# A change to a kernel

A Trainium2 kernel in raw Bass. Each change is traced through the code before it is run; then its result is given, and at the end why.

## The inputs

From the reference program:

~~~python
D_MODEL = 1024
BATCH = 1
SEQ = 1024
DEPTH = 1
MEM_LEN = 256
ROPE_THETA = 10000.0
MAX_POS_OFFSET = 1024
RET_HEADS = 4
RET_DK = 64
RET_DV = 64
RET_CHUNK = 128
RET_W = RET_HEADS * RET_DV
SGU_GROUPS = 4
SGU_DIM = 64
SGU_CHUNK = 128
SGU_W = SGU_GROUPS * SGU_DIM
MLA_HEADS = 8
MLA_Q_RANK = 256
MLA_KV_RANK = 128
MLA_NOPE = 64
MLA_ROPE = 32
MLA_V = 64
MLA_W = MLA_HEADS * MLA_V
ATTN_BLOCK = 128
D_MIX = RET_W + SGU_W + MLA_W
IN_COLS = 4 * RET_W + 2 * SGU_W + MLA_Q_RANK + MLA_KV_RANK + MLA_ROPE
XA_HEADS = 4
XA_DIM = 128
XA_W = XA_HEADS * XA_DIM
N_EXPERTS = 16
N_GROUPS = 4
EXPERTS_PER_GROUP = N_EXPERTS // N_GROUPS
TOP_K = 2
D_EXPERT = 256
DEEPNORM_ALPHA = (2 * DEPTH) ** 0.25
DEEPNORM_BETA = (8 * DEPTH) ** -0.25
LN_EPS = 1e-5
kernel_name = 'hybrid_retention_sgu_mla_moe'
~~~

The reference program's inputs, by name, type and shape:

~~~text
x: float32 [1, 1024, 1024]
mem: float32 [1, 256, 1024]
positions: int32 [1, 1024]
w_in: float32 [1, 1024, 1952]
w_out: float32 [1, 1024, 1024]
sgu_ln_g: float32 [1, 256]
sgu_ln_b: float32 [1, 256]
sgu_w: float32 [1, 4, 128, 128]
sgu_b: float32 [1, 4, 128]
mla_q_norm_g: float32 [1, 256]
mla_w_uq: float32 [1, 256, 768]
mla_kv_norm_g: float32 [1, 128]
mla_w_ukv: float32 [1, 128, 1024]
xa_wq: float32 [1, 1024, 512]
xa_wk: float32 [1, 1024, 512]
xa_wv: float32 [1, 1024, 512]
xa_wo: float32 [1, 512, 1024]
ln_mix_g: float32 [1, 1024]
ln_mix_b: float32 [1, 1024]
ln_xa_g: float32 [1, 1024]
ln_xa_b: float32 [1, 1024]
ln_moe_g: float32 [1, 1024]
ln_moe_b: float32 [1, 1024]
router_w: float32 [1024, 16]
router_bias: float32 [16]
expert_w_gate: float32 [1, 16, 1024, 256]
expert_w_up: float32 [1, 16, 1024, 256]
expert_w_down: float32 [1, 16, 256, 1024]
~~~

## The kernel

This version passes the check below. Parts that the changes do not touch are left out, as marked.

~~~python
import math
import concourse.bass as bass
import numpy as np
from concourse import mybir
f32 = mybir.dt.float32
f32r = mybir.dt.float32r
i32 = mybir.dt.int32
bf16 = mybir.dt.bfloat16
ACT = mybir.ActivationFunctionType
ALU = mybir.AluOpType
AX = mybir.AxisListType
P = 128
S, D = 1024, 1024
NT = S // P
KD = D // P
# ... lines 16 to 21 left out
MQ = NOPE + ROPE
QR, KVR = 256, 128
# ... lines 24 to 39 left out
CHUNK_W = [2 * RW, 2 * RW, 2 * SW, QR + KVR + ROPE]
# ... lines 41 to 74 left out
def project(nc, k):
    at, A = k.at, k.dram
    RAWX, RAWW = 4, 8
    xhi = at("xhi", 73, [P, KD, S], f32r)
    xlo = at("xlo", 105, [P, KD, S], f32r)
    whi = at("whi", 137, [P, KD, 512], f32r)
    wlo = at("wlo", 153, [P, KD, 512], f32r)
    xraw = at("xraw", 169, [P, RAWX, S])
    wraw = at("wraw", 185, [P, RAWW, 512])
    ta = at("rope_a", 201, [P, 512])
    tb = at("rope_b", 203, [P, 512])
    ang = at("ang", 12, [P, NT, NF])
    turns = at("turns", 14, [P, NT, NF])
    posi = at("posi", 205, [P, NT], i32)
    posf = at("posf", 205.125, [P, NT])
    ssq = at("ssq", 205.25, [P, NT, 2])
    stat = at("stat", 205.5, [P, 6])
    mv = at("mv", 205.625, [P, 2])
    rs = at("rs", 205.75, [P, 2])
    halfs = at("halfs", 205.875, [P, 2])
    junk = at("junk", 205.9375, [P, 256])
    gsg = at("sgu_g", 10, [P, SW])
    bsg = at("sgu_bb", 11, [P, SW])
    x_loaded = [k.sem(f"x_loaded{i}") for i in range(RAWX)]
    x_late_loaded = [k.sem(f"x_late_loaded{i}") for i in range(RAWX)]
    x_late_hi_done, x_late_lo_done = k.sem("x_late_hi_done"), k.sem("x_late_lo_done")
    HALF = S // 2
    EARLY, LATE = slice(0, HALF), slice(HALF, S)
    w_loaded = [k.sem(f"w_loaded{i}") for i in range(RAWW)]
    small_loaded = k.sem("small_loaded")
    norm_loaded = k.sem("norm_loaded")
    x_hi_done = k.sem("x_hi_done")
    x_lo_done = k.sem("x_lo_done")
    w_hi_done = k.sem("w_hi_done")
    w_lo_done = k.sem("w_lo_done")
    w_slice_used = k.sem("w_slice_used")
    unit_summed = k.sem("unit_summed")
    unit_taken = k.sem("unit_taken")
    act_part = k.sem("act_part")
    dve_chain = k.sem("dve_chain")
    var_ready = k.sem("var_ready")
    rstd_ready = k.sem("rstd_ready")
    pool_chain = k.sem("pool_chain")
    angles = k.sem("angles")
    tables = k.sem("tables")
    with nc.psum_tensor("unit_ps", [P, 4, 512], f32) as ps, \
            nc.Block() as block:
        units = [(c, t) for c in (CH_QK, CH_LAT, CH_UV, CH_VG) for t in range(NT)]
        order = [CH_QK, CH_LAT, CH_UV, CH_VG]
        BANKS = 4
        def slice_free(eng, c, s):
            if c and s < KD - 1:
                eng.wait_ge(w_slice_used, (c - 1) * (KD - 1) + s + 1)
            elif c:
                eng.wait_ge(unit_summed, c * NT)
        def next_slices(u, split_w):
            c = u // NT
            if u % NT == NT - 1 and c < 3:
                for s in range(KD - 1):
                    split_w(c + 1, s)
            elif c and u % NT == 0:
                split_w(c, KD - 1)
        @block.sync
        def _(sp):
            for c in range(4):
                for s in range(KD):
                    n = c * KD + s
                    if c == 0:
                        if s >= RAWX:
                            sp.wait_ge(x_late_lo_done, s - RAWX + 1)
                        sp.dma_start(xraw[:, s % RAWX, EARLY], A["xT"][s][:, EARLY]).then_inc(x_loaded[s % RAWX], 16)
                    if n >= RAWW:
                        sp.wait_ge(w_lo_done, n - RAWW + 1)
                    w = CHUNK_W[order[c]]
                    o = CHUNK_AT[order[c]]
                    sp.dma_start(wraw[:, s, 0:w], A["w_in"][s * P:(s + 1) * P, o:o + w]).then_inc(w_loaded[s], 16)
                    if c == 0:
                        sp.dma_start(xraw[:, s % RAWX, LATE], A["xT"][s][:, LATE]).then_inc(x_late_loaded[s % RAWX], 16)
                    if n == 2:
                        sp.dma_start(k.cst[:], A["cst"]).then_inc(small_loaded, 16)
                        sp.dma_start(posi[:], A["positions"]).then_inc(small_loaded, 16)
                if c == 0:
# ... lines 157 to 162 stand in the diff
            sp.dma_start(k.wuq[:], A["w_uq"].rearrange("(k p) n -> p k n", p=P)).then_inc(k.up_loaded, 16)
            sp.dma_start(k.wukv[:], A["w_ukv"]).then_inc(k.up_loaded, 16)
            sp.dma_start(k.wsg[:], A["sgu_wT"]).then_inc(k.up_loaded, 16)
        @block.scalar
        def _(act):
            def split_w(c, s):
                n = c * KD + s
                w = CHUNK_W[order[c]]
                act.wait_ge(w_loaded[s], 16 * (c + 1))
                slice_free(act, c, s)
                act.activation(whi[:, s, 0:w], wraw[:, s, 0:w], ACT.Copy).then_inc(w_hi_done, 1)
            def split_late(s):
                act.wait_ge(x_late_loaded[s % RAWX], 16 * (s // RAWX + 1))
                act.activation(xhi[:, s, LATE], xraw[:, s % RAWX, LATE], ACT.Copy).then_inc(x_late_hi_done, 1)
            for s in range(KD):
                act.wait_ge(x_loaded[s % RAWX], 16 * (s // RAWX + 1))
                act.activation(xhi[:, s, EARLY], xraw[:, s % RAWX, EARLY], ACT.Copy).then_inc(x_hi_done, 1)
                split_w(0, s)
                if s:
                    split_late(s - 1)
                if s == KD - 1:
                    split_late(s)
                    act.wait_ge(angles, 1)
                    act.activation(k.sin[:], ang[:], ACT.Sin).then_inc(tables, 1)
                    act.wait_ge(angles, 2)
                    act.activation(k.cos[:], turns[:], ACT.Sin).then_inc(tables, 1)
            n_part = 0
            for u, (c, t) in enumerate(units):
                b = u % BANKS
                next_slices(u, split_w)
                act.wait_ge(unit_summed, u + 1)
                if c == CH_VG:
                    act.activation(k.rv[:, t, :], ps[:, b, 0:RW], ACT.Copy).then_inc(act_part, 1)
                    if t >= 2:
                        act.wait_ge(unit_taken, u - 1)
                    act.activation(xraw[:, t % 2, 0:RW], ps[:, b, RW:2 * RW], ACT.Tanh, scale=0.5).then_inc(act_part, 1)
                elif c == CH_UV:
                    act.activation(k.su[:, t, :], ps[:, b, 0:SW], ACT.Copy).then_inc(act_part, 1)
                elif c == CH_LAT:
                    if t:
                        act.wait_ge(act_part, 2 * t)
                    act.activation(junk[:, 0:QR], ps[:, b, 0:QR], ACT.Square, accum_out=ssq[:, t, 0:1]).then_inc(act_part, 1)
                    act.wait_ge(act_part, 2 * t + 1)
                    act.activation(junk[:, 0:KVR], ps[:, b, QR:QR + KVR], ACT.Square, accum_out=ssq[:, t, 1:2]).then_inc(act_part, 1)
        @block.tensor
        def _(pe):
            def part(u, s):
                c, t = units[u]
                ci, b, w = u // NT, u % BANKS, CHUNK_W[c]
                if ci == 0 and t == 0:
                    pe.wait_ge(x_lo_done, s + 1)
                if t == 0:
                    pe.wait_ge(w_lo_done, ci * KD + s + 1)
                hi, lo = xhi[:, s, t * P:(t + 1) * P], xlo[:, s, t * P:(t + 1) * P]
                o = ps[:, b, 0:w]
                pe.matmul(o, hi, whi[:, s, 0:w], start=(s == 0), stop=False)
                pe.matmul(o, hi, wlo[:, s, 0:w], start=False, stop=False)
                last = pe.matmul(o, lo, whi[:, s, 0:w], start=False, stop=(s == KD - 1))
                if s == KD - 1:
                    last.then_inc(unit_summed, 1)
                elif t == NT - 1:
                    last.then_inc(w_slice_used, 1)
            for s in range(KD):
                for u in range(BANKS):
                    part(u, s)
            pe.wait_ge(x_late_lo_done, KD)
            for u in range(BANKS, len(units)):
                pe.wait_ge(unit_taken, u - BANKS + 1)
                for s in range(KD):
                    part(u, s)
        @block.vector
        def _(dve):
            chain = [0]
            def link(ins):
                chain[0] += 1
                ins.then_inc(dve_chain, 1)
                dve.wait_ge(dve_chain, chain[0])
            def split_w(c, s):
                n = c * KD + s
                w = CHUNK_W[order[c]]
                dve.wait_ge(w_hi_done, n + 1)
                dve.tensor_tensor(wlo[:, s, 0:w], wraw[:, s, 0:w], whi[:, s, 0:w].bitcast(f32), ALU.subtract)\
                   .then_inc(w_lo_done, 1)
            def reduce_angles(s):
                magic = 1.5 * 2.0 ** 23
                p1, p2 = 6.28125, 0.0019350051879882812
                p3 = 2 * math.pi - p1 - p2
                pi = 3.1415925
                if s == 2:
                    dve.wait_ge(small_loaded, 32)
                    link(dve.tensor_copy(posf[:], posi[:]))
                    freq = k.cst[:, None, C_FREQ:C_FREQ + NF]
                    link(dve.tensor_tensor(ang[:], over(posf[:, :, None], [P, NT, NF]), over(freq, [P, NT, NF]), ALU.mult))
                elif s == 3:
                    link(dve.tensor_scalar(turns[:], ang[:], 1.0 / (2 * math.pi), magic, ALU.mult, ALU.add))
                    link(dve.tensor_scalar(turns[:], turns[:], magic, None, ALU.subtract))
                elif s in (4, 5):
                    for part in ((p1, p2) if s == 4 else (p3,)):
                        link(dve.scalar_tensor_tensor(ang[:], turns[:], -part, ang[:], ALU.mult, ALU.add))
                elif s == 6:
                    link(dve.tensor_scalar(ang[:], ang[:], -pi, pi, ALU.max, ALU.min))
                    dve.scalar_tensor_tensor(turns[:], ang[:], -1.0, ang[:], ALU.mult, ALU.min).then_inc(angles, 1)
                    dve.wait_ge(angles, 1)
                    dve.tensor_scalar(turns[:], turns[:], math.pi / 2, None, ALU.add).then_inc(angles, 1)
            def prepare_weights():
                dve.wait_ge(k.up_loaded, 96)
                for s in range(2):
                    last = dve.tensor_scalar(k.wuq[:, s, :], k.wuq[:, s, :], k.gq[:, s:s + 1], None, ALU.mult)
                last.then_inc(k.up_ready, 1)
                dve.tensor_scalar(k.wukv[:], k.wukv[:], k.gkv[:, 0:1], None, ALU.mult).then_inc(k.up_ready, 1)
                dve.tensor_tensor(k.wsg[:], k.wsg[:], over(k.cst[:, None, C_TRI:C_TRI + P], [P, SG, P]), ALU.mult)\
                   .then_inc(k.up_ready, 1)
            def split_late(s):
                dve.wait_ge(x_late_hi_done, s + 1)
                dve.tensor_tensor(xlo[:, s, LATE], xraw[:, s % RAWX, LATE], xhi[:, s, LATE].bitcast(f32), ALU.subtract)\
                   .then_inc(x_late_lo_done, 1)
            for s in range(KD):
                dve.wait_ge(x_hi_done, s + 1)
                dve.tensor_tensor(xlo[:, s, EARLY], xraw[:, s % RAWX, EARLY], xhi[:, s, EARLY].bitcast(f32), ALU.subtract)\
                   .then_inc(x_lo_done, 1)
                split_w(0, s)
                if s:
                    split_late(s - 1)
                if s == KD - 1:
                    split_late(s)
                reduce_angles(s)
            dve.wait_ge(tables, 2)
# ... lines 290 to 299 stand in the diff
                    a3, b3 = (z[:].rearrange("p (g f) -> p g f", f=32) for z in (ta, tb))
                    dve.tensor_tensor(a3, x, cb, ALU.mult)
                    dve.tensor_tensor(b3, x, sb_, ALU.mult).then_inc(unit_taken, 1)
                    dve.wait_ge(unit_taken, u + 1)
                    a4, b4, o4 = (z.rearrange("p (g i f) -> p g i f", i=2, f=32) for z in (ta[:], tb[:], k.qk[:, t, :]))
                    dve.tensor_tensor(o4[:, :, 0, :], a4[:, :, 0, :], b4[:, :, 1, :], ALU.subtract)
                    link(dve.tensor_tensor(o4[:, :, 1, :], b4[:, :, 0, :], a4[:, :, 1, :], ALU.add))
                elif c == CH_LAT:
                    x = ps[:, b, QR + KVR:QR + KVR + ROPE]
                    dve.wait_ge(act_part, 2 * t + 2)
                    dve.tensor_tensor(ta[:, 0:ROPE], x, k.cos[:, t, 32:64], ALU.mult)
                    link(dve.tensor_tensor(tb[:, 0:ROPE], x, k.sin[:, t, 32:64], ALU.mult))
                    dve.tensor_tensor(k.kr[:, t, 0:16], ta[:, 0:16], tb[:, 16:32], ALU.subtract)
                    link(dve.tensor_tensor(k.kr[:, t, 16:32], tb[:, 0:16], ta[:, 16:32], ALU.add))
                    dve.wait_ge(rstd_ready, t + 1)
                    dve.tensor_scalar(k.cq[:, t, :], ps[:, b, 0:QR], rs[:, 0:1], None, ALU.mult)
                    dve.tensor_scalar(k.ckv[:, t, :], ps[:, b, QR:QR + KVR], rs[:, 1:2], None, ALU.mult)\
                       .then_inc(unit_taken, 1)
                elif c == CH_UV:
                    dve.wait_ge(act_part, 2 * NT + t + 1)
                    link(dve.bn_stats(stat[:], ps[:, b, SW:2 * SW]))
                    dve.bn_aggr(mv[:], stat[:]).then_inc(var_ready, 1)
                    dve.wait_ge(rstd_ready, NT + t + 1)
                    dve.tensor_scalar(ta[:, 0:SW], ps[:, b, SW:2 * SW], mv[:, 0:1], rs[:, 0:1], ALU.subtract, ALU.mult)\
                       .then_inc(unit_taken, 1)
                    dve.wait_ge(unit_taken, u + 1)
                    link(dve.tensor_tensor(tb[:, 0:SW], ta[:, 0:SW], gsg[:], ALU.mult))
                    link(dve.tensor_tensor(k.sv[:, t, :], tb[:, 0:SW], bsg[:], ALU.add))
                else:
                    dve.wait_ge(act_part, 3 * NT + 2 * t + 2)
                    dve.scalar_tensor_tensor(k.sg[:, t, :], xraw[:, t % 2, 0:RW], 1.0, ps[:, b, RW:2 * RW], ALU.add, ALU.mult)\
                       .then_inc(unit_taken, 1)
        @block.gpsimd
        def _(pool):
            chain = [0]
            def link(ins):
                chain[0] += 1
                ins.then_inc(pool_chain, 1)
                pool.wait_ge(pool_chain, chain[0])
            link(pool.memset(halfs[:], -0.5))
            for t in range(NT):
                pool.wait_ge(act_part, 2 * t + 2)
                link(pool.tensor_scalar(ssq[:, t, 0:1], ssq[:, t, 0:1], 1.0 / QR, EPS, ALU.mult, ALU.add))
                link(pool.tensor_scalar(ssq[:, t, 1:2], ssq[:, t, 1:2], 1.0 / KVR, EPS, ALU.mult, ALU.add))
                if t:
                    pool.wait_ge(unit_taken, NT + t)
                pool.tensor_tensor(rs[:], ssq[:, t, :], halfs[:], ALU.pow).then_inc(rstd_ready, 1)
            for t in range(NT):
                pool.wait_ge(var_ready, t + 1)
                link(pool.tensor_scalar(mv[:, 1:2], mv[:, 1:2], EPS, None, ALU.add))
                pool.wait_ge(unit_taken, 2 * NT + t)
                pool.tensor_tensor(rs[:, 0:1], mv[:, 1:2], halfs[:, 0:1], ALU.pow).then_inc(rstd_ready, 1)
def prepare(nc, k):
    at, A, cst = k.at, k.dram, k.cst
    lat = at("lat_T", 185, [P, 2, QR + KVR])
    qkt = at("qk_T", 188, [P, 2, 4 * P])
    wuq, wukv, wsg, sgb = k.wuq, k.wukv, k.wsg, k.sgb
    sc = at("ret_scores", 204, [P, RH, P])
    qdt = at("ret_qd", 206, [P, 2 * P])
    mv4 = at("ret_mv", 10.25, [P, RH, 2])
    st4 = at("ret_stat", 10.375, [P, RH, 6])
    rs4 = at("ret_rstd", 10.5, [P, RH])
    half4 = at("ret_half", 10.5625, [P, RH])
    ve4 = at("ret_var", 10.625, [P, RH])
    state = at("ret_state", 10.75, [P, 2, 2 * RD])
    qtok = at("q_tok", 89, [P, 2, MH, MQ])
    ta = at("mla_rope_a", 95, [P, MH, ROPE])
    tb = at("mla_rope_b", 96, [P, MH, ROPE])
    kd = at("ret_kd", 97, [P, 2, RH, RD])
    on = at("ret_on", 99, [P, RH, RD])
    ident = cst[:, C_ID:C_ID + P]
    HD = 4 * MQ
    state_zeroed = k.sem("state_zeroed")
    lat_t = k.sem("lat_t")
    qk_t = k.sem("qk_t")
    v_sum = k.sem("v_sum")
    q_sum = k.sem("q_sum")
    sc_sum = k.sem("sc_sum")
    kv_sum = k.sem("kv_sum")
    out_sum = k.sem("out_sum")
    kn_sum = k.sem("kn_sum")
    q_t = k.sem("q_t")
    lat_copied = k.sem("lat_copied")
    qk_copied = k.sem("qk_copied")
    v_copied = k.sem("v_copied")
    qn_copied = k.sem("qn_copied")
    kn_copied = k.sem("kn_copied")
    qT_copied = k.sem("qT_copied")
    kr_copied = k.sem("kr_copied")
    qd_made = k.sem("qd_made")
    sc_decayed = k.sem("sc_decayed")
    q_rotated = k.sem("q_rotated")
    var_ready = k.sem("var_ready2")
    rstd_ready = k.ret_rstd_ready = k.sem("rstd_ready2")
    out_taken = k.sem("out_taken")
    state_made = k.sem("state_made")
    kd_made = k.sem("kd_made")
    dve_chain = k.sem("chain2")
    pool_chain = k.sem("pool_chain2")
    with nc.psum_tensor("banks2", [P, 8, 512], f32) as ps, \
            nc.Block() as block:
        k.ret_last = on, mv4, rs4, ps
        @block.sync
        def _(sp):
            sp.wait_ge(lat_t, NT)
            sp.dma_start(k.mem_early[:], A["memT"].rearrange("(s p) n -> p s n", p=P)).then_inc(k.early_loaded, 16)
            wk = A["xa_wk"].rearrange("(s p) n -> p s n", p=P)
            for h in range(KEYS_EARLY):
                sp.dma_start(k.wk_early[h][:], wk[:, :, h * XD:(h + 1) * XD]).then_inc(k.early_loaded, 16)
        @block.tensor
        def _(pe):
            def latents_T(t):
                if t:
                    pe.wait_ge(kr_copied, t)
                pe.transpose(ps[:, 0, 0:P], k.cq[:, t, 0:P], ident)
                pe.transpose(ps[:, 0, P:2 * P], k.cq[:, t, P:2 * P], ident)
                pe.transpose(ps[:, 0, 2 * P:3 * P], k.ckv[:, t, :], ident)
                pe.transpose(ps[0:ROPE, 0, 3 * P:4 * P], k.kr[:, t, :], ident).then_inc(lat_t, 1)
            def ret_T(t):
                if t:
                    pe.wait_ge(qk_copied, t)
                for j in range(4):
                    last = pe.transpose(ps[:, 1, j * P:(j + 1) * P], k.qk[:, t, j * P:(j + 1) * P], ident)
                last.then_inc(qk_t, 1)
            latents_T(0)
            ret_T(0)
            for t in range(NT):
                b = t % 2
                if t == 0:
                    pe.wait_ge(state_zeroed, 1)
                    pe.wait_ge(k.up_ready, 3)
                pe.wait_ge(lat_copied, t + 1)
# ... lines 432 to 444 stand in the diff
                    pe.wait_ge(state_made, t)
                for h in (0, 2, 1, 3):
                    r = slice(RD * (h % 2), RD * (h % 2) + RD)
                    q, kk = (qkt[r, b, (j + h // 2) * P:(j + h // 2 + 1) * P] for j in (0, 2))
                    o = ps[:, 5 + h % 2, (h % 2) * 2 * P + (h // 2) * P:(h % 2) * 2 * P + (h // 2 + 1) * P]
                    last = pe.matmul(o, kk, q, start=True, stop=True)
                last.then_inc(sc_sum, 1)
                if t:
                    pe.wait_ge(out_taken, t)
# ... lines 454 to 459 stand in the diff
                    pe.matmul(ps[:, 7, j * P:(j + 1) * P], qdt[:, j * P:(j + 1) * P], state[:, j, :], start=True, stop=False)
                    for h in (2 * j, 2 * j + 1):
                        last = pe.matmul(ps[:, 7, h * RD:(h + 1) * RD], sc[:, h, :], k.rv[:, t, h * RD:(h + 1) * RD],
                                         start=False, stop=(h == 2 * j + 1))
                last.then_inc(out_sum, 1)
                if t + 1 < NT:
                    pe.wait_ge(kd_made, t + 1)
                    for j in range(2):
                        last = pe.matmul(ps[:, 6, j * P:(j + 1) * P],
                                         kd[:, b, 2 * j:2 * j + 2, :].rearrange("p h d -> p (h d)"),
                                         k.rv[:, t, j * P:(j + 1) * P], start=True, stop=True)
                    last.then_inc(kv_sum, 1)
                    latents_T(t + 1)
                    ret_T(t + 1)
                for j in range(4):
                    last = pe.matmul(ps[:, 5, j * P:(j + 1) * P], wukv[:, j * P:(j + 1) * P],
                                     lat[:, b, QR:QR + KVR], start=True, stop=True)
                last.then_inc(kn_sum, 1)
                pe.wait_ge(q_rotated, t + 1)
                for h in range(MH):
                    last = pe.transpose(ps[0:MQ, 3 + h // 4, (h % 4) * P:(h % 4 + 1) * P], qtok[:, b, h, :], ident)
                last.then_inc(q_t, 1)
        @block.scalar
        def _(act):
            def copy_latents(t):
                act.wait_ge(lat_t, t + 1)
                act.activation(lat[:, t % 2, :], ps[:, 0, 0:QR + KVR], ACT.Copy).then_inc(lat_copied, 1)
                act.wait_ge(qk_t, t + 1)
                if t >= 2:
                    act.wait_ge(qd_made, t - 1)
                act.activation(qkt[:, t % 2, :], ps[:, 1, :], ACT.Copy).then_inc(qk_copied, 1)
            copy_latents(0)
            for t in range(NT):
                tok = slice(t * P, (t + 1) * P)
                act.wait_ge(v_sum, t + 1)
                act.activation(k.v[:, t, :], ps[:, 2, :], ACT.Copy).then_inc(v_copied, 1)
                act.wait_ge(q_sum, t + 1)
                act.activation(qtok[:, t % 2, :, 0:NOPE].rearrange("p (j h) d -> p j h d", j=2),
                               ps[:, 3:5, 0:HD].rearrange("p j (h d) -> p j h d", d=MQ)[:, :, :, 0:NOPE], ACT.Copy)\
                   .then_inc(qn_copied, 1)
                if t + 1 < NT:
                    copy_latents(t + 1)
                act.wait_ge(kn_sum, t + 1)
                for j in range(2):
                    act.activation(k.kT[0:NOPE, j:MH:2, tok],
                                   ps[NOPE * j:NOPE * (j + 1), 5, :].rearrange("p (h t) -> p h t", t=P), ACT.Copy)\
                       .then_inc(kn_copied, 1)
                act.wait_ge(q_t, t + 1)
                for j in range(2 if t + 1 < NT else 1):
                    act.activation(k.qT[0:MQ, t, 4 * j:4 * j + 4, :],
                                   ps[0:MQ, 3 + j, :].rearrange("p (h t) -> p h t", t=P), ACT.Copy, scale=MLA_SCALE)\
                       .then_inc(qT_copied, 1)
        @block.vector
        def _(dve):
            chain = [0]
            def link(ins):
                chain[0] += 1
                ins.then_inc(dve_chain, 1)
                dve.wait_ge(dve_chain, chain[0])
            dve.memset(state[:], 0.0).then_inc(state_zeroed, 1)
            for t in range(NT):
                b = t % 2
                tok = slice(t * P, (t + 1) * P)
                dve.wait_ge(lat_copied, t + 1)
                dve.tensor_copy(k.kT[NOPE:MQ, :, tok], over(ps[0:ROPE, 0:1, 3 * P:4 * P], [ROPE, MH, P]))\
                   .then_inc(kr_copied, 1)
                dve.wait_ge(qk_copied, t + 1)
                if t:
                    dve.wait_ge(out_sum, t)
                dve.tensor_tensor(qdt[:], qkt[:, b, 0:2 * P], cst[:, C_QDEC:C_QDEC + 2 * P], ALU.mult).then_inc(qd_made, 1)
                dve.wait_ge(sc_sum, t + 1)
                decay = cst[:, C_DEC:C_DEC + RH * P].rearrange("p (h n) -> p h n", n=P)
                for j in range(2):
                    last = dve.tensor_tensor(sc[:, j:RH:2, :], ps[:, 5 + j, 2 * P * j:2 * P * (j + 1)].rearrange("p (h n) -> p h n", n=P),
                                             decay[:, j:RH:2, :], ALU.mult)
                last.then_inc(sc_decayed, 1)
                dve.wait_ge(qn_copied, t + 1)
                x = ps[:, 3:5, 0:HD].rearrange("p j (h d) -> p j h d", d=MQ)[:, :, :, NOPE:MQ]
                for j in range(2):
                    cb, sb_ = (over(z[:, t:t + 1, 32:64], [P, 4, ROPE]) for z in (k.cos, k.sin))
# ... lines 540 to 572 left out
                else:
                    dve.wait_ge(q_t, NT)
                    dve.tensor_scalar(k.qT[0:MQ, t, 4:8, :], ps[0:MQ, 4, :].rearrange("p (h t) -> p h t", t=P), MLA_SCALE, None, ALU.mult)\
                       .then_inc(qT_copied, 1)
# ... lines 577 to 619 left out
    dve_chain, zeroed = k.sem("chain3"), k.sem("zeroed")
# ... lines 621 to 624 left out
    on, mv4, rs4, ret_ps = k.ret_last
# ... lines 626 to 855 left out
    dve_chain, pool_chain = k.sem("chain4"), k.sem("pool_chain4")
# ... lines 857 to 973 left out
def cross_attend(nc, k):
# ... lines 975 to 1035 left out
    q_sum, q_taken, q_t, qT_taken = k.sem("xq_sum"), k.sem("xq_taken"), k.sem("xq_t"), k.sem("xqT_taken")
# ... lines 1037 to 1042 left out
    dve_chain, pool_chain = k.sem("chain6"), k.sem("pool_chain6")
    flat = "p j c -> p (j c)"
    BATCHES = [(0, 4), (4, 6), (6, 8)]
    with nc.psum_tensor("x_tps", [P, 2, 512], f32) as tps, nc.psum_tensor("x_qps", [P, 512], f32) as qps, \
# ... lines 1047 to 1051 left out
        def _(sp):
# ... lines 1053 to 1064 left out
            sp.wait_ge(q_sum, NT)
# ... lines 1066 to 1068 left out
        def _(pe):
# ... lines 1070 to 1079 left out
            def queries(t, parts):
# ... lines 1081 to 1092 left out
                if parts[-1] == KD - 1:
                    last.then_inc(q_sum, 1)
# ... lines 1095 to 1236 left out
        def _(act):
            def x_high(t):
                act.wait_ge(x_t, t + 1)
                if t:
                    act.wait_ge(q_sum, t)
# ... lines 1242 to 1254 left out
            for t in range(NT + 1):
# ... lines 1256 to 1260 left out
                if t < NT:
                    act.wait_ge(q_sum, t + 1)
# ... lines 1263 to 1911 left out
def program(nc, A, upto=99):
# ... lines 1913 to 1924 left out
    k.cq = at("cq", 60, [P, NT, QR])
# ... lines 1926 to 1933 left out
    k.wuq = at("w_uq", 192, [P, QR // P, MH * MQ])
# ... lines 1935 to 1937 left out
    k.up_loaded, k.up_ready = k.sem("up_loaded"), k.sem("up_ready")
# ... lines 1939 to 1972 left out
def layouts(x, mem, positions, w_in, w_out, sgu_ln_g, sgu_ln_b, sgu_w, sgu_b,
# ... lines 1974 to 1985 left out
    a["q_norm_g"] = c(mla_q_norm_g.reshape(QR // P, P).T)
# ... lines 1987 to 2011 left out
~~~

## The check

Each version is built for the chip and then run in the instruction-level simulator with its race detector on. The run must end, and the outputs must be finite and agree with the reference within bounds. A version can fail by a data race, a semaphore race, a deadlock, NaN or inf, wrong values, a read of memory that it has not written, or a refusal by the build. The simulator fills memory that was never written with NaN and refuses most reads of bytes that still belong to an earlier tile.

## Change 1, to the kernel above

~~~diff
--- before.py
+++ after.py
@@ -157,6 +157,7 @@
                     sp.dma_start(gsg[:], over(A["sgu_ln_g"], [P, SW])).then_inc(norm_loaded, 16)
                     sp.dma_start(bsg[:], over(A["sgu_ln_b"], [P, SW])).then_inc(norm_loaded, 16)
             sp.wait_ge(w_lo_done, 4 * KD)
+            sp.wait_ge(unit_taken, 3 * NT + 1)
             sp.dma_start(k.gq[:], A["q_norm_g"]).then_inc(k.up_loaded, 16)
             sp.dma_start(k.gkv[:], A["kv_norm_g"]).then_inc(k.up_loaded, 16)
             sp.dma_start(k.sgb[:], A["sgu_bT"]).then_inc(k.up_loaded, 16)
@@ -290,10 +291,15 @@
             dve.wait_ge(norm_loaded, 32)
             for u, (c, t) in enumerate(units):
                 b = u % BANKS
-                next_slices(u, split_w)
+                c_at = u // NT
+                if u % NT == NT - 1 and c_at < 3:
+                    for s in range(KD - 1):
+                        split_w(c_at + 1, s)
                 if u == 3 * NT + 3:
                     prepare_weights()
                 dve.wait_ge(unit_summed, u + 1)
+                if u % NT == NT - 1 and c_at < 3:
+                    split_w(c_at + 1, KD - 1)
                 if c == CH_QK:
                     x = ps[:, b, :].rearrange("p (g f) -> p g f", f=32)
                     cb, sb_ = over(k.cos[:, t:t + 1, 0:32], [P, 16, 32]), over(k.sin[:, t:t + 1, 0:32], [P, 16, 32])
@@ -432,13 +438,6 @@
                 if t:
                     pe.wait_ge(v_copied, t)
                 pe.matmul(ps[:, 2, :], lat[:, b, QR:QR + KVR], wukv[:, MW:2 * MW], start=True, stop=True).then_inc(v_sum, 1)
-                if t:
-                    pe.wait_ge(qT_copied, 2 * t)
-                for j in range(2):
-                    for s in range(QR // P):
-                        last = pe.matmul(ps[:, 3 + j, 0:HD], lat[:, b, s * P:(s + 1) * P],
-                                         wuq[:, s, j * HD:(j + 1) * HD], start=(s == 0), stop=(s == QR // P - 1))
-                last.then_inc(q_sum, 1)
                 pe.wait_ge(qk_copied, t + 1)
                 if t:
                     pe.wait_ge(kn_copied, 2 * t)
@@ -454,6 +453,13 @@
                 for g in range(SG):
                     pe.matmul(ps[:, 7, RW + g * SD:RW + (g + 1) * SD], wsg[:, g, :],
                               k.sv[:, t, g * SD:(g + 1) * SD], start=True, stop=True)
+                if t:
+                    pe.wait_ge(qT_copied, 2 * t)
+                for j in range(2):
+                    for s in range(QR // P):
+                        last = pe.matmul(ps[:, 3 + j, 0:HD], lat[:, b, s * P:(s + 1) * P],
+                                         wuq[:, s, j * HD:(j + 1) * HD], start=(s == 0), stop=(s == QR // P - 1))
+                last.then_inc(q_sum, 1)
                 pe.wait_ge(sc_decayed, t + 1)
                 pe.wait_ge(qd_made, t + 1)
                 for j in range(2):
~~~

### Trace

1. Hunks in order.
 - `@block.sync` gains `sp.wait_ge(unit_taken, 3 * NT + 1)`, value 25, before the six `up_loaded` DMAs.
 - The DVE unit loop drops `next_slices`. Slices 0..6 of the next chunk stay before the `unit_summed` wait. Slice 7 moves from the start of unit 8(c+1) to unit 8c+7, after its `unit_summed` wait.
 - In `prepare`, the PE q matmuls (banks 3 and 4, `lat`, `wuq`, `qT_copied`, `q_sum`) move from before the scores to after the SGU matmuls.

2. Can SP's wait for 25 starve `prepare_weights`? Each DVE unit branch increments `unit_taken` once, so unit 24 makes it 25. `prepare_weights` waits `up_loaded` 96 at u == 27, after units 24, 25 and 26. Unit 24 needs PE, ACT's Copy and Tanh, and `w_lo_done` 32, none of which needs `up_loaded`. SP then issues six DMAs, 6*16 = 96. Only DVE increments `unit_taken`, so no mixed increments meet this wait.

3. `w_lo_done` 32 now arrives during unit 23, before its DVE work. Can an up load overwrite something unit 23 still uses? The wait for 25 follows unit 24, and unit 23 ends with `link(... k.sv[:, t, :] ...)`, so its `ta`, `tb` and `ps` reads are complete. `w_uq` at 192 lies over `wraw` (185 to 201), whose last reader is the split that makes `w_lo_done` 32.

4. Does slice 7 on DVE deadlock with ACT? At u=7 DVE waits `unit_summed` 8, then `w_hi_done` 16. ACT at u=7 waits `unit_summed` 8, does no QK work, and goes to u=8, where `next_slices` runs `split_w(1, 7)`. That waits `w_loaded[7]` 32, whose DMA needed `w_lo_done` 8, and `unit_summed` 8. It never waits for DVE to take unit 7.

5. The middle and last trips: at u=15 ACT does two Squares, waiting only on its own `act_part`, then `split_w(2, 7)` gives 24. At u=23 it copies `k.su`, then `split_w(3, 7)` gives 32. Neither needs `unit_taken`. PE unit 8 waits `unit_taken` 5, already reached after unit 4, and its s=7 part waits `w_lo_done` 16, so nothing circles back.

6. Is `wlo[:, 7]` overwritten early? Its last reader in chunk c is unit 8c+7, whose last matmul increments `unit_summed` to 8(c+1). DVE waits exactly that value first. The increment order 0..6, 7 is unchanged, so SP's `w_lo_done` waits still name the right slice.

7. Now the PE move, t=0: v matmul, scores, SGU, q, then `sc_decayed` 1. ACT's `q_sum` 1 wait comes after the v copy. DVE decay needs only `sc_sum` 1 and comes before `qn_copied`, so PE reaches the output matmuls. `up_ready` 3 and `lat_copied` 1 still precede the `wuq` and `lat` reads.

8. t=3: what did the old `qT_copied` 6 position protect? Scores write banks 5 and 6. Bank 5's earlier key readers are closed by `pe.wait_ge(kn_copied, 2 * t)`; the printed `state_made` wait stands before the scores. ACT may still read banks 3 and 4 during them, which are different banks. The q matmuls carry their own `qT_copied` 6 wait, and tile 2's rotation was met by `q_rotated` 3 before its transposes.

9. Lifetimes of `lat` and `qkt`: `copy_latents(4)` rewrites slot 0 while tile 2's keys and scores used it. ACT waits `q_sum` 4, and PE starts and completes matmuls in program order, so those reads precede. At t=7 ACT makes one qT copy and DVE the other; no later q matmul in the block waits on them.

10. q now stands behind `pe.wait_ge(out_taken, t)`. Could `out_taken` t need `q_sum` t+1? DVE waits `qn_copied` t+1 in trip t, so a release of tile t-1 made after that rotation would close a cycle. The increment is in left-out lines. Tile t-1's state update must fall in DVE trip t-1, since PE needs `state_made` t before scores t; nothing printed puts the output release a trip later. No cycle is shown, but this stays open.

11. Accumulation flags: each q group opens with start on its own bank, 3 or 4. Bank 7's SGU groups finish earlier in the queue and the retention start flag follows as before. The inserted matmuls touch no bit of bank 7. DVE's decay reads banks 5 and 6 while q writes 3 and 4, so no collision.

12. The riskiest printed access is the earlier `wlo[:, 7]` rewrite, closed by `dve.wait_ge(unit_summed, u + 1)`. The remaining risk is a deadlock through the unseen `out_taken` increment. No printed line yields a fault, so the forecast is a pass.

Verdict before the run: it passes the check (chance of passing: 83 in 100).

### Result

The version passed the check. It also gave the right result on a Trainium2 chip.

## Why change 1 passed

A near version failed with a data race:

~~~text
RaceCondition: Single-core race (core 0)
READ(sgu_g_113) without proper synchronization with prior op WRITE(q_norm_g_69) that updates up_loaded to 16, but this READ only waited on up_loaded >= 0. The prior op is SDMA packets on HWDGE queue of SP (qSPDynamicHW) engines 0,1,2,3,4,5,6,7,8,9,10,11,12,13,14,15 (#52 on engine 0).
Prior Instruction I-199 :  SP DMACopy wait:S[w_lo_done]>=32 out=[dt.float32@q_norm_g_69_set:[[2, 128], [1, 2]]] in=[dt.float32@q_norm_g_set:[[2, 128], [1, 2]]] queue=qSPDynamicHW mode=Copy oob_is_err=True cce_op=AluOpType.bypass single_packet=False ant_dge_precooked=True  update:S[up_loaded]+=16
[cut]
~~~

From that version to this one:

~~~diff
--- before.py
+++ after.py
@@ -158,4 +158,5 @@
                     sp.dma_start(bsg[:], over(A["sgu_ln_b"], [P, SW])).then_inc(norm_loaded, 16)
             sp.wait_ge(w_lo_done, 4 * KD)
+            sp.wait_ge(unit_taken, 3 * NT + 1)
             sp.dma_start(k.gq[:], A["q_norm_g"]).then_inc(k.up_loaded, 16)
             sp.dma_start(k.gkv[:], A["kv_norm_g"]).then_inc(k.up_loaded, 16)
~~~

The most fragile place is the lifetime of `gsg`, now that `split_w(c_at + 1, KD - 1)` runs before the DVE work of unit 23. That split brings `w_lo_done` to 32, so `sp.wait_ge(w_lo_done, 4 * KD)` no longer implies that unit 23 has read `gsg`. In the kernel before the change, the last slice was split at the start of unit 24, after all the `link(...)` calls of unit 23, and this ordered the reads before the loads.

The near version lacks only `sp.wait_ge(unit_taken, 3 * NT + 1)`. Its message pairs I-199, the load of `q_norm_g_69` after `w_lo_done` >= 32, with the read of `sgu_g_113`. The two evidently share memory, though the address of `k.gq` is left out. The read is unit 23's multiply by `gsg[:]`: the multiplies of units 16 to 22 are linked before the split that makes `w_lo_done` 32.

With the line, SP waits for 25. Only unit 24 makes that value, and DVE reaches it after unit 23's last two links have waited for the multiply by `gsg[:]` and the add of `bsg[:]`. Unit 24 itself needs none of the up loads; `prepare_weights` first waits for them at u == 27, so the added wait closes no cycle. The deciding rule comes from the message and the code: a load over bytes of another buffer must be ordered after the last read of those bytes by a compute engine.

The trace in hindsight. The forecast was right. Step 3 decided it: it asked whether an up load could hit something unit 23 still uses and closed it with the wait for 25 and unit 23's final link. It listed `ta`, `tb` and `ps` but not `gsg` or `bsg`, so the buffer that the near run names was covered by the argument without being seen. Step 12 accordingly ranked `wlo[:, 7]` as the riskiest access, where the near run points to `gsg`. Step 10 rested on the left-out `out_taken` increment; the pass settles that no deadlock arises there. Step 2's claim that the wait for 25 starves nothing is borne out as well.

To carry over. When a split or release is moved ahead of other work on its engine, check every wait on its semaphore for reads it ordered only by program position, including small operands such as `gsg` whose memory a later load may reuse.
